# A change to a kernel

A Trainium2 kernel in Tile for eight cores. Each change is traced through the code before it is run; then its result is given, and at the end why.

## The inputs

From the reference program:

~~~python
D_MODEL = 1024
BATCH = 1
SEQ = 512
DEPTH = 2
GRID_W = 64
CTX_LEN = 256
HEAD_DIM = 64
GQA_Q_HEADS = 8
GQA_KV_HEADS = 2
GQA_GROUP = GQA_Q_HEADS // GQA_KV_HEADS
DIFF_HEADS = 4
DIFF_V_DIM = 2 * HEAD_DIM
CONV_CH = 512
CONV_WIDTH = 31
D_FF = -(-8 * D_MODEL // (3 * 256)) * 256
Q_BLOCK = 128
ROPE_THETA = 10000.0
EPS = 1e-6
ATTN_SCALE = HEAD_DIM ** -0.5
GQA_Q_W = GQA_Q_HEADS * HEAD_DIM
GQA_KV_W = GQA_KV_HEADS * HEAD_DIM
DIFF_QK_W = DIFF_HEADS * 2 * HEAD_DIM
DIFF_V_W = DIFF_HEADS * DIFF_V_DIM
CONV_IN_W = 2 * CONV_CH
IN_WIDTHS = (GQA_Q_W, GQA_KV_W, GQA_KV_W, DIFF_QK_W, DIFF_QK_W, DIFF_V_W, CONV_IN_W)
D_IN = sum(IN_WIDTHS)
IN_OFFSETS = tuple(int(v) for v in np.cumsum(IN_WIDTHS)[:-1])
N_BRANCH = 3
kernel_name = "hybrid_gqa_diffattn_conformer_prefix_dit"
~~~

The reference program's inputs, by name, type and shape, before any split over the cores:

~~~text
x: bfloat16 [1, 512, 1024]
c: bfloat16 [1, 1024]
ctx: bfloat16 [1, 256, 1024]
c_ctx: bfloat16 [1024]
w_mod: bfloat16 [2, 1024, 6144]
b_mod: bfloat16 [2, 6144]
g_norm1: bfloat16 [2, 1024]
w_in: bfloat16 [2, 1024, 3328]
w_gate: bfloat16 [2, 1024, 3072]
b_gate: bfloat16 [2, 3072]
g_q_gqa: bfloat16 [2, 64]
g_k_gqa: bfloat16 [2, 64]
g_q_diff: bfloat16 [2, 64]
g_k_diff: bfloat16 [2, 64]
lambda_q1: bfloat16 [2, 64]
lambda_k1: bfloat16 [2, 64]
lambda_q2: bfloat16 [2, 64]
lambda_k2: bfloat16 [2, 64]
g_subln: bfloat16 [2, 128]
w_dw: bfloat16 [2, 31, 512]
b_dw: bfloat16 [2, 512]
g_conv_ln: bfloat16 [2, 512]
b_conv_ln: bfloat16 [2, 512]
w_a: bfloat16 [2, 512, 1024]
w_b: bfloat16 [2, 512, 1024]
w_c: bfloat16 [2, 512, 1024]
w_out: bfloat16 [2, 1024, 1024]
g_norm2: bfloat16 [2, 1024]
w_ffn_in: bfloat16 [2, 1024, 5632]
w_ffn_out: bfloat16 [2, 2816, 1024]
~~~

## The kernel

This version passes the check below. Parts that the changes do not touch are left out, as marked.

~~~python
import math
import ml_dtypes
import numpy as np
from concourse import bass, mybir
AF = mybir.ActivationFunctionType
ALU = mybir.AluOpType
AX = mybir.AxisListType
BF = mybir.dt.bfloat16
F32 = mybir.dt.float32
I32 = mybir.dt.int32
FR = mybir.dt.float32r
G8 = [list(range(8))]
W8 = ("core_a", "core_b", "hbm")
EPS = 1e-6
D = 1024
NT = 768
CT = 256
FF = 2816
FS = 352
def input_shard_spec():
    return {
        "x": (None, None, W8),
# ... lines 23 to 35 left out
def _rope_table():
    t = np.arange(512)
    row, col = (t // 64).astype(np.float32), (t % 64).astype(np.float32)
    inv = (10000.0 ** (-np.arange(16, dtype=np.float32) / 16)).astype(np.float32)
    ang = np.stack([row[:, None] * inv, col[:, None] * inv], axis=1)
    c, s = np.cos(ang), np.sin(ang)
    cc = np.stack([c, c], axis=2).reshape(512, 64)
    ss = np.stack([-s, s], axis=2).reshape(512, 64)
    return np.concatenate([cc, ss], axis=1).astype(np.float32)
def kernel(tc, ins, outs):
    Kernel(tc, ins, outs).run()
class Kernel:
    def __init__(self, tc, ins, outs):
        self.tc, self.nc, self.ins, self.out = tc, tc.nc, ins, outs[0]
        self.cm = None
        self.recent = []
    def open_block(self, name, sems, bufs, skip=0):
        if self.cm is not None:
            self.cm.__exit__(None, None, None)
        self.r = {k: pool.tile(shape, dt, name=f"r_{name}_{k}", **kw) for k, (pool, shape, dt, kw) in bufs.items()}
        self.cm = self.tc.collective(
            replica_groups=G8, shared_outs=[t[:] for t in self.r.values()], sems=sems + skip, stream=name
        )
        self.cc = self.cm.__enter__()
        self.free = list(self.cc.sems)[skip:]
    def close_block(self):
        self.cm.__exit__(None, None, None)
        self.cm = None
    def send(self, *transfers):
        sem = self.free.pop(0)
        tot = 0
        for dst, src, pat, sizes in transfers:
            tot += self.cc.remote_dma_broadcast_einops(dst, src, remote_sem=sem, repeat=pat, sizes=sizes)
        self.cc.wait_inc(sem, tot, acquire=[t[0] for t in transfers])
    def load(self, out, in_, pace=None):
        nc = self.nc
        if pace is not None:
            if len(self.recent) >= pace:
                nc.sync.keepalive_nop([nc.sync.lower_ap(self.recent[-pace])])
            self.recent.append(out)
        nc.sync.dma_start(out=out, in_=in_)
    def fence(self, ap):
        self.nc.sync.keepalive_nop([self.nc.sync.lower_ap(ap)])
    def psA(self):
        return self.pA.tile([128, 2, 512], F32, name="psA", tag="A")
    def psS(self):
        return self.pS.tile([128, 512], F32, name="psS", tag="S")
    def psT(self):
        return self.pS.tile([128, 1024], BF, name="psT", tag="S")
    def warm(self, n):
        ps = self.psS()
        for _ in range(n):
            self.nc.tensor.matmul(ps[:], lhsT=self.idb[:], rhs=self.wsrc[:], start=True, stop=True)
    def rsqrt(self, v, n, eps):
        y = self.sb.tile([128, n], F32, name="rs_y", tag=f"rs_y{n}", bufs=3)
        x = self.sb.tile([128, n], F32, name="rs_x", tag=f"rs_x{n}", bufs=3)
        self.nc.gpsimd.tensor_scalar(out=x[:], in0=v, scalar1=eps, scalar2=None, op0=ALU.add)
        self.nc.gpsimd.tensor_tensor(out=y[:], in0=x[:], in1=self.mhalf[:, 0:n], op=ALU.pow)
        return y
    def run(self):
# ... lines 96 to 101 left out
        ):
            with tc.sbuf_pool(name="p0", bufs=1) as self.ph:
                self.setup()
                list(self.mods(0, [0, 1]))
                self.weights0()
                self.stagger(self.norm_b(0, 0, c, f"sr{c}", f"hT{c}") for c in range(3))
                self.warm(10)
                self.setup2()
                self.project(0)
                att = self.attention(0)
                next(att)
            with tc.sbuf_pool(name="p1", bufs=1, reuse_waits="tile") as self.ph:
                self.recent = []
                self.weights2(0)
                self.tab1 = self.tables(1)
                next(self.tab1)
                self.weights3(0)
                self.weights1()
                self.wmod(1, [0, 1, 2])
                list(att)
                self.ffn_phase(0)
                self.project(1)
                list(self.attention(1))
                self.ffn_phase(1)
    def open_b0(self):
        sb = self.sb
        b = {f"sr{c}": (sb, [128, 8, 2], F32, {"tag": f"sr{c}"}) for c in range(3)}
        b.update({f"hT{c}": (self.ph, [128, 8, CT], FR, {}) for c in range(3)})
        self.open_block("b0", 6, b, skip=40)
    def open_attn(self, l):
        sb = self.sb
        lat = l == 1
        chunks = (1, 2) if lat else (0, 1, 2)
        b = {}
        if not lat:
            b["csr0"] = (sb, [128, 8, 4], F32, {"tag": "csr0"})
        b["csr1"] = (sb, [128, 8, 8], F32, {"tag": "csr1"})
        for c in chunks:
            b[f"og{c}"] = (sb, [128, 4, CT], BF, {"tag": f"og{c}"})
            b[f"od{c}"] = (sb, [128, 8, 128], BF, {"tag": f"od{c}"})
            b[f"oc{c}"] = (sb, [128, 4, CT], BF, {"tag": f"oc{c}"})
        b["sh"] = (sb, [128, 8, 4], BF, {"tag": "sh"})
        self.open_block(f"at{l}", (len(chunks) * 3 + (2 if lat else 3)), b)
    def open_ffn(self, l):
        sb, ph = self.sb, self.ph
        chunks = (1, 2) if l else (0, 1, 2)
        b = {}
        for c in chunks:
            b[f"m{c}"] = (ph, [128, 8, CT], BF, {"tag": f"hT{c}_0"})
            b[f"sr{c}"] = (sb, [128, 8, 2], F32, {"tag": f"sr{c}"})
            b[f"h{c}"] = (ph, [128, 8, CT], BF, {"tag": f"hT{c}_1"})
        for c in chunks[:2]:
            b[f"f{c}"] = (ph, [128, 2, 8, CT], BF, {"tag": "hr", "bufs": 2})
            b[f"fb{c}"] = (ph, [128, 6, CT], BF, {"tag": "hrb", "bufs": 3})
        n = len(chunks) * 3 + 6
        if l:
            b["x1"] = (ph, [128, 8, 2, 128], BF, {"tag": "hT0_0"})
            b["x2"] = (ph, [128, 8, 2, 128], BF, {"tag": "hT0_1"})
            n += 2
        self.open_block(f"ff{l}", n, b)
    def open_next(self):
        sb, ph = self.sb, self.ph
        b = {f"f2{k}": (ph, [128, 8, CT], BF, {"tag": f"hT{k}_1"}) for k in range(2)}
        b["fb2"] = (ph, [128, 6, CT], BF, {"tag": "hrb", "bufs": 3})
        for c in range(3):
            b[f"sr{c}"] = (sb, [128, 8, 2], F32, {"tag": f"sr{c}"})
            b[f"hT{c}"] = (ph, [128, 8, CT], BF, {"tag": f"hT{c}_0"})
        self.open_block("nx", 9, b)
    def shift_send(self, l):
        nc, sb = self.nc, self.sb
        t = sb.tile([128, 2, 2], BF, name=f"shs{l}")
        m = self.mod[l][:, 3, :]
        nc.vector.tensor_copy(t[:, 0], m)
        nc.vector.tensor_tensor(out=t[:, 1], in0=m, in1=t[:, 0], op=ALU.subtract)
        self.sh = self.r["sh"]
        self.send((self.sh[:], t[:].rearrange("p v s -> p (v s)"), "R p f -> S p R f", None))
    def shift_bias(self, l):
# ... lines 179 to 188 left out
        fb = self.fb = self.sb.tile([128, 6, 2], F32, name=f"fb{l}")
# ... lines 190 to 193 left out
    def setup(self):
        nc, sb, ins = self.nc, self.sb, self.ins
# ... lines 196 to 202 left out
        W = self.W = [{}, {}]
        self.idb = sb.tile([128, 128], BF, name="idb")
        load(self.idb[:], idb_d[:, :])
        xin = self.ph.tile([128, 6, 128], BF, name="xin")
        load(xin[:, 0:2, :], ins["ctx"][0].rearrange("(b p) f -> p b f", p=128))
        load(xin[:, 2:6, :], ins["x"][0].rearrange("(b p) f -> p b f", p=128))
        cin = self.ph.tile([16, 128], BF, name="cin")
        load(cin[0:8, :], ins["c"][0].rearrange("(k p) -> k p", p=128))
        load(cin[8:16, :], ins["c_ctx"].rearrange("(k p) -> k p", p=128))
        vrow = self.ph.tile([16, 128], BF, name="vrow")
# ... lines 213 to 215 left out
        self.idf = sb.tile([128, 128], F32, name="idf")
        load(self.idf[:], idf_d[:, :])
        self.wmod(0, [0, 1])
        self.onesb = sb.tile([128, 1], BF, name="onesb")
        nc.vector.memset(self.onesb[:], 1.0)
        onesf = self.ph.tile([128, 192], F32, name="onesf0")
        nc.gpsimd.memset(onesf[:], 0.0)
        nc.gpsimd.memset(onesf[:, 64:192], 1.0)
        self.onesr = sb.tile([128, 128], FR, name="onesr")
        nc.vector.tensor_copy(self.onesr[:], onesf[:, 64:192])
        self.half = sb.tile([128, 2, 128], FR, name="half")
# ... lines 227 to 230 left out
        self.mhalf = sb.tile([128, 10], F32, name="mhalf")
        nc.gpsimd.memset(self.mhalf[:], -0.5)
        self.wsrc = sb.tile([128, 512], BF, name="wsrc")
        nc.vector.memset(self.wsrc[:], 0.0)
        self.mask2 = sb.tile([128, 2], F32, name="mask2")
# ... lines 236 to 238 left out
        self.xf = sb.tile([128, NT], F32, name="xf")
# ... lines 240 to 247 left out
        cth = self.ph.tile([16, 128], F32, name="cth")
        nc.scalar.activation(out=cth[:], in_=cin[:], func=AF.Tanh, scale=0.5)
        csil = self.ph.tile([16, 2, 128], BF, name="csil")
        nc.vector.scalar_tensor_tensor(out=cth[:], in0=cth[:], scalar=1.0, in1=cin[:], op0=ALU.add, op1=ALU.mult)
        nc.vector.tensor_scalar_mul(out=cth[:], in0=cth[:], scalar1=0.5)
        nc.vector.tensor_copy(csil[:, 0], cth[:])
        nc.vector.tensor_tensor(out=csil[:, 1], in0=cth[:], in1=csil[:, 0], op=ALU.subtract)
        self.cT = sb.tile([128, 8, 4], BF, name="cT")
# ... lines 256 to 264 left out
        self.vec = sb.tile([128, 90], F32, name="vec")
        nc.vector.tensor_copy(self.vec[:, 0:16], pv[:, 0:16])
        self.mod = [sb.tile([128, 6, 2], F32, name=f"mod{l}") for l in range(2)]
        self.aa = [sb.tile([128, 2, 2], F32, name=f"aa{l}") for l in range(2)]
        self.gtm = [sb.tile([128, 2, 2], F32, name=f"gtm{l}") for l in range(2)]
    def setup_loads(self):
        nc, sb, ins = self.nc, self.sb, self.ins
# ... lines 272 to 275 left out
        vrow2 = self.ph.tile([6, 128], BF, name="vrow2")
        load(vrow2[0:6, :], ins["b_gate"].rearrange("l (q n) -> (l q) n", q=3)[:, bass.ds(pid * 128, 128)])
        vrow3 = self.ph.tile([68, 2, 64], BF, name="vrow3")
# ... lines 279 to 283 left out
    def setup2(self):
        nc, sb, ins = self.nc, self.sb, self.ins
# ... lines 286 to 288 left out
        gsub = self.ph.tile([128, 2, 128], BF, name="gsub")
        load(gsub[:], ins["g_subln"][:, :].partition_broadcast(128))
        lamt = self.ph.tile([128, 4, 2, 64], BF, name="lamt")
# ... lines 292 to 295 left out
        self.idr = sb.tile([128, 128], FR, name="idr")
        nc.vector.tensor_copy(self.idr[:], self.idf[:])
        self.k0 = sb.tile([64, NT], FR, name="k0")
        self.q0 = sb.tile([64, NT], FR, name="q0")
        self.kd = sb.tile([128, NT], FR, name="kd")
        self.qd = sb.tile([128, 384], FR, name="qd")
        self.vg = sb.tile([128, 6, 64], BF, name="vg")
        self.vd = sb.tile([128, 6, 128], BF, name="vd")
        self.ul = sb.tile([128, 512 + 30], BF, name="ul")
        self.uc = sb.tile([128, 256 + 30], BF, name="uc")
        for t, n in ((self.ul, 512), (self.uc, 256)):
            nc.vector.memset(t[:, 0:15], 0.0)
            nc.vector.memset(t[:, 15 + n :], 0.0)
        self.setup3 = lambda: self._setup3(vrow2, vrow3, gsub, lamt)
    def _setup3(self, vrow2, vrow3, gsub, lamt):
        nc, sb = self.nc, self.sb
# ... lines 312 to 316 left out
        wh = sb.tile([128, 62], F32, name="wh")
        nc.vector.tensor_scalar_mul(out=wh[:], in0=self.vec[:, 28:90], scalar1=0.5)
        id2 = sb.tile([128, 64], F32, name="id2")
        nc.vector.tensor_tensor(out=id2[:], in0=self.idf[:, 0:64], in1=self.idf[:, 64:128], op=ALU.add)
        self.wh, self.id2 = wh, id2
        self.hb = sb.tile([128, 6], F32, name="hb")
        nc.vector.tensor_scalar_mul(out=self.hb[:], in0=self.vec[:, 16:22], scalar1=0.5)
        self.lnh = sb.tile([128, 4], F32, name="lnh")
        nc.vector.tensor_scalar_mul(out=self.lnh[:], in0=self.vec[:, 24:28], scalar1=0.5)
        yield
        self.wd = [self.build_wd(0)]
        yield
        self.gsubs, self.nlam = [], []
        init = [0.8 - 0.6 * math.exp(-0.3 * l) for l in range(2)]
        lp = self.ph.tile([128, 2, 2, 64], F32, name="lp")
        ld = self.ph.tile([128, 2, 2], F32, name="ld")
        for l in range(2):
            gsl = sb.tile([128, 128], F32, name=f"gsl{l}")
            nc.gpsimd.tensor_scalar(out=gsl[:], in0=gsub[:, l, :], scalar1=1.0 - init[l], scalar2=None, op0=ALU.mult)
            self.gsubs.append(gsl)
            for i in range(2):
                nc.gpsimd.tensor_tensor(out=lp[:, l, i], in0=lamt[:, 2 * i, l], in1=lamt[:, 2 * i + 1, l], op=ALU.mult)
        yield
        nc.vector.tensor_reduce(
# ... lines 341 to 343 left out
        for l in range(2):
            nl = sb.tile([128, 1], F32, name=f"nl{l}")
            nc.gpsimd.tensor_tensor(out=nl[:], in0=ld[:, l, 1:2], in1=ld[:, l, 0:1], op=ALU.subtract)
            nc.gpsimd.tensor_scalar(out=nl[:], in0=nl[:], scalar1=-init[l], scalar2=None, op0=ALU.add)
            self.nlam.append(nl)
    def wmod(self, l, qs):
        W = self.W[l].setdefault("mod", {})
        src = self.ins["w_mod"][l].rearrange("(k p) (q n) -> q p k n", p=128, q=6)
        for q in qs:
            W[q] = self.ph.tile([128, 8, 128], BF, name=f"wmod{l}_{q}", tag="wst", bufs=4 if l == 0 else 3)
            self.load(W[q][:], src[q][:, :, bass.ds(self.spid * 128, 128)], pace=3)
    def win_cols(self, l):
        win = self.ins["w_in"][l].rearrange("(k p) n -> p k n", p=128)
        p, sh, skv = self.spid, self.spid // 2, self.spid // 4
        col = lambda o, n: win[:, :, bass.ds(o, n)]
        return {
            "gq": col(p * 64, 64),
# ... lines 361 to 368 left out
    def gate_cols(self, l):
        wg = self.ins["w_gate"][l].rearrange("(k p) (q n) -> q p k n", p=128, q=3)
        return [wg[q][:, :, bass.ds(self.spid * 128, 128)] for q in range(3)]
    def weights0(self):
        nc, w, ph = self.nc, self.W[0], self.ph
        w["qkv"] = ph.tile([128, 8, 448], FR, name="wqkv0")
        w["dq"] = ph.tile([128, 8, 128], FR, name="wdq0")
        w["cv"] = ph.tile([128, 8, 128], FR, name="wcv0")
        w["g"] = ph.tile([128, 3, 8, 128], FR, name="wg0")
        c = self.win_cols(0)
        def stage(dst, *srcs):
            st = ph.tile([128, 8, 128], BF, name="wst", tag="wst", bufs=4)
            o = 0
            for s in srcs:
                n = s.shape[-1]
                self.load(st[:, :, o : o + n], s, pace=3)
                o += n
            return lambda: nc.scalar.copy(dst, st[:, :, 0:o])
        via = lambda *a: stage(*a)()
        q = w["qkv"]
        via(q[:, :, 0:128], c["gq"], c["gk"])
# ... lines 390 to 394 left out
        self.cast_cv = stage(w["cv"][:], c["ca"], c["cg"])
        self.cast_g = lambda: [stage(w["g"][:, i], s) for i, s in enumerate(self.gate_cols(0))]
    def weights1(self):
        w, ph = self.W[1], self.ph
        w["qkv"] = ph.tile([128, 8, 448], BF, name="wqkv1")
        w["dq"] = ph.tile([128, 8, 128], BF, name="wdq1")
        w["cv"] = ph.tile([128, 8, 128], BF, name="wcv1")
        w["g"] = ph.tile([128, 3, 8, 128], BF, name="wg1")
        c = self.win_cols(1)
        o = 0
        for nm in ("gq", "gk", "dk", "gv", "dv"):
            n = c[nm].shape[-1]
            self.load(w["qkv"][:, :, o : o + n], c[nm], pace=2)
            o += n
    def weights1b(self):
        w, c = self.W[1], self.win_cols(1)
        self.load(w["dq"][:], c["dq"], pace=1)
        self.load(w["cv"][:, :, 0:64], c["ca"], pace=1)
        self.load(w["cv"][:, :, 64:128], c["cg"], pace=1)
    def weights1c(self):
        w = self.W[1]
        for i, s in enumerate(self.gate_cols(1)):
            self.load(w["g"][:, i], s, pace=3)
    def weights2(self, l):
        w, ins = self.W[l], self.ins
        for nm in ("w_a", "w_b", "w_c"):
            t = w[nm] = self.ph.tile([128, 4, 128], BF, name=f"{nm}{l}", tag=nm)
            if nm == "w_b":
                self.load(t[:], ins[nm][l].rearrange("(h p) n -> p h n", p=128), pace=3)
            else:
                src = ins[nm][l].rearrange("(R a b) n -> a R b n", R=8, a=4)
                for a in range(4):
                    self.load(t[:, a, :], src[a], pace=3)
        w["out"] = self.ph.tile([128, 8, 128], BF, name=f"wout{l}", tag="wout")
        self.load(w["out"][:], ins["w_out"][l].rearrange("(k p) n -> p k n", p=128), pace=3)
    def weights3(self, l):
        w, ins = self.W[l], self.ins
        fin = ins["w_ffn_in"][l].rearrange("(k p) n -> p k n", p=128)
        w["fi"] = self.ph.tile([128, 8, 2, FS], BF, name=f"wfi{l}", tag="wfi")
        self.load(w["fi"][:, :, 0, :], fin[:, :, bass.ds(self.spid * FS, FS)], pace=3)
        self.load(w["fi"][:, :, 1, :], fin[:, :, bass.ds(self.spid * FS + FF, FS)], pace=3)
        w["fo"] = self.ph.tile([128, 8, 2, 128], BF, name=f"wfo{l}", tag="wfo")
        w["fo2"] = self.ph.tile([128, 6, 128], BF, name=f"wfo2{l}", tag="wfo2")
# ... lines 438 to 443 left out
    def tables(self, l):
        nc, sb, ph = self.nc, self.sb, self.ph
        rr = ph.tile([128, 6, 128], F32, name="rr", tag="mm", bufs=2)
        gg = ph.tile([128, 2, 4, 64], F32, name="gg", tag="mm", bufs=2)
        gb = ph.tile([128, 4, 64], BF, name="gb", tag="gb")
# ... lines 449 to 458 left out
            nc.vector.tensor_scalar_mul(out=gs[:, i], in0=gb[:, i], scalar1=0.125 if i in (0, 3) else 1.0)
        gv = gs.rearrange("p i (a h f) -> p (i a) h f", h=2, f=16)
        gw = gsw.rearrange("p i (a h f) -> p (i a) h f", h=2, f=16)
        for h in range(2):
            nc.vector.tensor_copy(gw[:, :, h, :], gv[:, :, 1 - h, :])
        CG = sb.tile([128, 2, 10, 64], F32, name=f"CG{l}", tag="CG")
        SG = sb.tile([128, 2, 10, 64], F32, name=f"SG{l}", tag="SG")
        GC = sb.tile([128, 10, 64], F32, name=f"GC{l}", tag="GC")
        self.CG, self.SG, self.GC = CG, SG, GC
        tys = (0, 1, 2, 2)
        Gv = GC[:, 0:8, :].rearrange("p (b h) d -> p b h d", b=2)
        for hd, ty in enumerate(tys):
            nc.vector.tensor_copy(Gv[:, :, hd, :], gs[:, ty, :].unsqueeze(1).to_broadcast([128, 2, 64]))
        nc.vector.tensor_copy(GC[:, 8:10, :], gs[:, 3, :].unsqueeze(1).to_broadcast([128, 2, 64]))
        yield
        for T, o, g in ((CG, 0, gs), (SG, 64, gsw)):
            for c in range(2):
                tab = rt[:, 2 * c : 2 * c + 2, o : o + 64]
                Tv = T[:, c, 0:8, :].rearrange("p (b h) d -> p b h d", b=2)
                for hd, ty in enumerate(tys):
                    nc.vector.tensor_tensor(
                        out=Tv[:, :, hd, :], in0=tab, in1=g[:, ty, :].unsqueeze(1).to_broadcast([128, 2, 64]), op=ALU.mult
                    )
                nc.vector.tensor_tensor(
                    out=T[:, c, 8:10, :],
                    in0=rtd[:, c, o : o + 64].unsqueeze(1).to_broadcast([128, 2, 64]),
                    in1=g[:, 3, :].unsqueeze(1).to_broadcast([128, 2, 64]),
                    op=ALU.mult,
                )
                yield
    def build_wd(self, l):
        wd = self.sb.tile([128, 31, 64], BF, name=f"wd{l}", tag="wd")
        self.nc.vector.tensor_tensor(
            out=wd[:],
            in0=self.id2[:].unsqueeze(1).to_broadcast([128, 31, 64]),
            in1=self.wh[:, l * 31 : (l + 1) * 31].unsqueeze(2).to_broadcast([128, 31, 64]),
            op=ALU.mult,
        )
        return wd
    def mods(self, l, qs):
        nc = self.nc
        q0, n = qs[0], len(qs)
        pm = self.psS()
        for i, q in enumerate(qs):
            for k in range(8):
                nc.tensor.matmul(
                    pm[:, 4 * i : 4 * i + 4], lhsT=self.W[l]["mod"][q][:, k, :], rhs=self.cT[:, k, :], start=(k == 0), stop=(k == 7)
                )
        yield
        m = self.mod[l]
        mv = m[:, q0 : q0 + n, :]
        pv = pm[:, 0 : 4 * n].rearrange("p (q v s) -> p q v s", v=2, s=2)
        nc.vector.tensor_tensor(
            out=mv, in0=pv[:, :, 0, :], in1=self.vec[:, l * 6 + q0 : l * 6 + q0 + n].unsqueeze(2).to_broadcast([128, n, 2]), op=ALU.add
        )
        nc.vector.tensor_tensor(out=mv, in0=pv[:, :, 1, :], in1=mv, op=ALU.add)
        if 1 in qs:
            self.scale_col(l, 0)
        if 4 in qs:
            self.scale_col(l, 1)
        for i, q in ((0, 2), (1, 5)):
            if q in qs:
                nc.vector.tensor_scalar_mul(out=self.gtm[l][:, i, :], in0=m[:, q, :], scalar1=0.5)
        yield
    def scale_col(self, l, i):
        nc = self.nc
        nc.vector.tensor_scalar(
            out=self.aa[l][:, i, :],
            in0=self.mod[l][:, 1 + 3 * i, :],
            scalar1=1.0,
            scalar2=self.vec[:, 12 + 2 * i + l : 13 + 2 * i + l],
            op0=ALU.add,
            op1=ALU.mult,
        )
    def norm_a(self, i, c, key):
        nc, sb = self.nc, self.sb
        xs = self.xf[:, c * CT : (c + 1) * CT]
        sq = sb.tile([128, CT], BF, name="sq", tag="sq", bufs=2)
        nc.scalar.activation(out=sq[:], in_=xs, func=AF.Square, scale=1.0 / 32)
        ps = self.psS()
        for b in range(2):
            nc.tensor.matmul(ps[:, b : b + 1], lhsT=sq[:, b * 128 : (b + 1) * 128], rhs=self.onesb[:], start=True, stop=True)
        st = sb.tile([128, 2], F32, name="st", tag="st", bufs=3)
        nc.vector.tensor_copy(st[:], ps[:, 0:2])
        self.send((self.r[key][:], st[:], "R p f -> S p R f", None))
    def norm_b(self, l, i, c, key, dst):
        nc, sb = self.nc, self.sb
        s = 1 if c == 0 else 0
        xs = self.xf[:, c * CT : (c + 1) * CT]
        ss = sb.tile([128, 2], F32, name="ss", tag="ss", bufs=3)
        nc.vector.tensor_reduce(out=ss[:], in_=self.r[key][:].rearrange("p r b -> p b r"), axis=AX.X, op=ALU.add)
        rs = self.rsqrt(ss[:], 2, EPS)
        yield
        dg = sb.tile([128, 2, 128], FR, name="dg", tag="dg", bufs=2)
        for b in range(2):
            nc.vector.tensor_scalar(out=dg[:, b], in0=self.idf[:], scalar1=rs[:, b : b + 1], scalar2=None, op0=ALU.mult)
        pb = self.psS()
        nc.tensor.matmul(pb[:, 0:CT], lhsT=self.onesr[:], rhs=dg[:].rearrange("p b t -> p (b t)"), start=True, stop=True)
        yield
        hf = sb.tile([128, CT], F32, name="hf", tag="hf")
        nc.vector.scalar_tensor_tensor(
            out=hf[:], in0=xs, scalar=self.aa[l][:, i, s : s + 1], in1=pb[:, 0:CT], op0=ALU.mult, op1=ALU.mult
        )
        wide = l == 0 and i == 0
        ho = sb.tile([128, CT], FR if wide else BF, name="ho", tag="ho", bufs=3)
        nc.vector.tensor_scalar(out=ho[:], in0=hf[:], scalar1=self.mod[l][:, 3 * i, s : s + 1], scalar2=None, op0=ALU.add)
        self.send((self.r[dst][:], ho[:], "R p f -> S p R f", None))
        yield
    def stagger(self, gens, warm=0):
        gens = list(gens)
        n = len(gens)
        for t in range(n + 2):
            if warm:
                self.warm(warm)
            for i in range(n - 1, -1, -1):
                if 0 <= t - i < 3:
                    next(gens[i])
    def qkv_mm(self, l, c, hT, queries):
        nc, sb, ph, w = self.nc, self.sb, self.ph, self.W[l]
        ps = self.psA()
        for b in range(2):
            lt = lambda k: hT[:, k, b * 128 : (b + 1) * 128]
            for k in range(8):
                nc.tensor.matmul(
# ... lines 583 to 589 left out
        if queries:
            n = 10
            if l == 0:
                hq = ph.tile([128, 8, 128], FR, name="hq", tag="hq")
# ... lines 594 to 603 left out
    def qkv_post(self, l, c, ps, n):
        nc, sb, ph = self.nc, self.sb, self.ph
        pf = ps[:].rearrange("p a b -> p (a b)")
        pq = pf[:, 0 : n * 64]
        d3 = lambda a: a.rearrange("p (n d) -> p n d", d=64)
        sc = ph.tile([128, 3, 640], F32, name="sc", tag="hr", bufs=2)
        nc.scalar.activation(out=sc[:, 0, 0 : n * 64], in_=pq, func=AF.Square, scale=0.125)
# ... lines 611 to 613 left out
        ss = sb.tile([128, n], F32, name="qss", tag=f"qss{n}", bufs=2)
# ... lines 615 to 617 left out
        xn = sc[:, 0, 0 : n * 64]
        nc.vector.tensor_tensor(out=d3(xn), in0=d3(pq), in1=rs[:].unsqueeze(2).to_broadcast([128, n, 64]), op=ALU.mult)
        mm = ph.tile([128, 2, 640], FR, name="mm", tag="mm", bufs=2)
        m1, t2 = mm[:, 0], mm[:, 1]
        tab = self.GC[:] if c == 0 else self.CG[:, c - 1]
        nc.vector.tensor_tensor(out=d3(m1[:, 0 : n * 64]), in0=d3(xn), in1=tab[:, 0:n, :], op=ALU.mult)
        parts = [m1]
        if c:
            v = lambda a: a.rearrange("p (g h f) -> p g h f", h=2, f=16)
            sg = self.SG[:, c - 1].rearrange("p n d -> p (n d)")
            for h in range(2):
                nc.vector.tensor_tensor(
                    out=v(t2[:, 0 : n * 64])[:, :, h, :],
                    in0=v(xn)[:, :, 1 - h, :],
                    in1=v(sg[:, 0 : n * 64])[:, :, h, :],
                    op=ALU.mult,
                )
            parts.append(t2)
        yield parts
    def qkv_tr(self, l, c, parts, queries):
# ... lines 638 to 652 left out
    def conv_in(self, l, c, hT):
        nc, sb, w = self.nc, self.sb, self.W[l]
        ps = self.psS()
        for k in range(8):
            nc.tensor.matmul(ps[:, 0:CT], lhsT=w["cv"][:, k, :], rhs=hT[:, k, :], start=(k == 0), stop=(k == 7))
        tg = sb.tile([64, CT], F32, name="cvt", tag="cvt")
# ... lines 659 to 661 left out
        for h in range(2):
            nc.vector.scalar_tensor_tensor(
                out=u[64 * h : 64 * h + 64, o : o + CT], in0=tg[:], scalar=1.0, in1=ps[0:64, 0:CT], op0=ALU.add, op1=ALU.mult
            )
    def conv_unit(self, l, lat):
        nc, sb = self.nc, self.sb
        u = self.ul if lat else self.uc
        hs = 256 if lat else 128
        nb = hs // 128
        wd = self.wd[l]
        ps = [self.psS(), self.psS()]
        for tt in range(16):
            for r in range(2):
# ... lines 675 to 677 left out
                for h in range(2):
                    nc.tensor.matmul(
                        ps[r][64 * h : 64 * h + 64, 0:hs],
                        lhsT=wd[64 * r : 64 * r + 64, t, :],
                        rhs=u[64 * r : 64 * r + 64, h * hs + t : h * hs + t + hs],
                        start=(tt == 0),
# ... lines 684 to 686 left out
        y = sb.tile([128, 2, hs], F32, name="cy", tag=f"cy{int(lat)}")
# ... lines 688 to 697 left out
        st = sb.tile([128, 2 * n], F32, name="cst", tag="cst", bufs=2)
# ... lines 699 to 704 left out
        ss = sb.tile([128, 2, n], F32, name="css", tag="css", bufs=2)
# ... lines 706 to 708 left out
        var = sb.tile([128, n], F32, name="cvar", tag="cvar", bufs=2)
        nc.gpsimd.tensor_tensor(out=var[:], in0=ss[:, 0], in1=ss[:, 0], op=ALU.mult)
        nc.gpsimd.tensor_tensor(out=var[:], in0=ss[:, 1], in1=var[:], op=ALU.subtract)
        nc.gpsimd.tensor_scalar(out=var[:], in0=var[:], scalar1=0.0, scalar2=None, op0=ALU.max)
        rs = self.rsqrt(var[:], n, EPS)
        rm = sb.tile([128, n], F32, name="crm", tag="crm", bufs=2)
        nc.gpsimd.tensor_tensor(out=rm[:], in0=ss[:, 0], in1=rs[:], op=ALU.mult)
        yield 1
        yield 1
        pb = self.psS()[:].rearrange("p (v t) -> p v t", v=2)
        for v, sc in enumerate((rs, rm)):
            if v:
                yield 1
            dg = sb.tile([128, 4, 128], FR, name="cdg", tag="cdg")
            for j in range(n):
                nc.vector.tensor_scalar(out=dg[:, (j % 2) * nb + j // 2], in0=self.idf[:], scalar1=sc[:, j : j + 1], scalar2=None, op0=ALU.mult)
            for h in range(2):
                nc.tensor.matmul(
# ... lines 727 to 733 left out
        z = sb.tile([128, hs], F32, name="cz", tag="cz")
        gl, bl = self.lnh[:, l : l + 1], self.lnh[:, 2 + l : 3 + l]
        nc.vector.scalar_tensor_tensor(out=z[:], in0=y[:, 0], scalar=gl, in1=pb[:, 0, 0:hs], op0=ALU.mult, op1=ALU.mult)
        nc.vector.scalar_tensor_tensor(out=z[:], in0=pb[:, 1, 0:hs], scalar=gl, in1=z[:], op0=ALU.mult, op1=ALU.subtract)
        th = sb.tile([128, hs], F32, name="cth2", tag="cth2")
        nc.scalar.activation(out=th[:], in_=z[:], func=AF.Tanh, scale=-1.0, bias=bl)
        nc.scalar.activation(out=z[:], in_=z[:], func=AF.Identity, scale=-1.0, bias=bl)
        yield 1
        o = sb.tile([128, hs], BF, name="co", tag="co", bufs=2)
        nc.vector.scalar_tensor_tensor(out=o[:], in0=th[:], scalar=1.0, in1=z[:], op0=ALU.add, op1=ALU.mult)
        pat = "R (a b) f -> S (R b) a f"
        if lat:
# ... lines 746 to 750 left out
    def score(self, q, k, nkey):
        nc, sb = self.nc, self.sb
        ps = self.psA()
        pf = ps[:].rearrange("p a b -> p (a b)")
        for s0 in range(0, nkey, 512):
            s1 = min(nkey, s0 + 512)
            nc.tensor.matmul(pf[:, s0:s1], lhsT=q, rhs=k[:, s0:s1], start=True, stop=True)
        return pf[:, 0:nkey]
    def rowmax(self, pf):
        mx = self.sb.tile([128, 1], F32, name="mx", tag="mx", bufs=4)
        self.nc.vector.reduce_max(mx[:], pf, axis=AX.X, negate=True)
        return mx
    def expo(self, pf, mx, p):
        sm = self.sb.tile([128, 1], F32, name="sm", tag="sm", bufs=4)
        self.nc.scalar.activation(out=p, in_=pf, func=AF.Exp, bias=mx[:], accum_out=sm[:])
        return sm
    def recip(self, sm):
        r = self.sb.tile([128, 1], F32, name="rc", tag="rc", bufs=4)
        self.nc.vector.reciprocal(r[:], sm[:])
        return r
    def flip(self, p, nk):
        pt = self.psT()
        for t in range(nk):
            self.nc.tensor.transpose(pt[:, t * 128 : (t + 1) * 128], p[:, t * 128 : (t + 1) * 128], self.idb[:])
        return pt
    def unflip(self, pt, nk):
        h = nk // 2
        a = self.sb.tile([128, 3, 128], BF, name="pTa", tag="pTa", bufs=2)
        b = self.sb.tile([128, 3, 128], BF, name="pTb", tag="pTb", bufs=2)
        v = pt[:].rearrange("p (n t) -> p n t", t=128)
        self.nc.vector.tensor_copy(a[:, 0:h], v[:, 0:h])
        self.nc.scalar.copy(b[:, 0:h], v[:, h : 2 * h])
        return [a[:, t] for t in range(h)] + [b[:, t] for t in range(h)]
    def gqa_unit(self, l, c, b):
        nc, sb = self.nc, self.sb
# ... lines 786 to 792 left out
        p = sb.tile([128, NT], BF, name="pe", tag="pe", bufs=3)
        sm = self.expo(pf, mx, p[:, 0:n])
        yield
        r = self.recip(sm)
        nc.vector.tensor_scalar(out=p[:, 0:n], in0=p[:, 0:n], scalar1=r[:], scalar2=None, op0=ALU.mult)
        yield
        pt = self.flip(p, nk)
# ... lines 800 to 808 left out
        if b == 1:
            ogs = sb.tile([64, CT], BF, name="ogs", tag="ogs", bufs=2)
# ... lines 811 to 813 left out
    def diff_unit(self, l, c, m):
        nc, sb = self.nc, self.sb
# ... lines 816 to 822 left out
        if m == 0:
            self.pp[c] = self.ph.tile([128, 2, NT], F32, name="pp", tag="hr", bufs=2)
# ... lines 825 to 828 left out
        if m == 0:
            nc.scalar.activation(out=pp[:, 0, 0:n], in_=pp[:, 0, 0:n], func=AF.Copy, scale=r[:])
            while True:
                yield
        nc.vector.tensor_tensor(out=r[:], in0=r[:], in1=self.nlam[l][:], op=ALU.mult)
        p = sb.tile([128, NT], BF, name="pe", tag="pe", bufs=3)
        nc.vector.scalar_tensor_tensor(
            out=p[:, 0:n], in0=pp[:, 1, 0:n], scalar=r[:], in1=pp[:, 0, 0:n], op0=ALU.mult, op1=ALU.add
        )
        yield
# ... lines 839 to 845 left out
        sq = sb.tile([128, 128], F32, name="dsq", tag="dsq", bufs=2)
        ss = sb.tile([128, 1], F32, name="dss", tag="dss", bufs=2)
# ... lines 848 to 850 left out
        db = sb.tile([128, 128], BF, name="db", tag="db", bufs=2)
        nc.vector.scalar_tensor_tensor(out=db[:], in0=po[:, 0:128], scalar=rs[:], in1=self.gsubs[l][:], op0=ALU.mult, op1=ALU.mult)
        pt = self.psT()
        nc.tensor.transpose(pt[:, 0:128], db[:], self.idb[:])
        ods = sb.tile([128, 128], BF, name="ods", tag="ods", bufs=2)
# ... lines 856 to 858 left out
    def attention(self, l):
        chunks = (1, 2) if l else (0, 1, 2)
        self.pp = {}
        units = []
        for c in chunks:
            units += [self.diff_unit(l, c, 0), self.diff_unit(l, c, 1), self.gqa_unit(l, c, 0), self.gqa_unit(l, c, 1)]
        fill = list(self.fillers)
        conv = {}
        if not l:
            conv[3] = self.conv_unit(l, False)
        if l:
            active = [self.cv]
        else:
            active = [self.conv_unit(l, True)]
            next(active[0])
        step = lambda i: next(units[i]) if 0 <= i < len(units) else None
        pend = iter(())
        mods = [] if l else [(1, [0, 1, 2])]
        step(0)
        self.ro = self.r
        self.mg = {}
        early = {15: 0, 16: 1} if l == 0 else {12: 1}
        for j in range(len(units) + 5):
# ... lines 882 to 889 left out
            if j in conv:
                active.append(conv[j])
                next(conv[j])
            for cv in active:
                next(cv, 0)
            if j in early:
                if j + 1 == len(units) + 5:
                    for cv in active:
                        for _ in cv:
                            pass
                self.merge(l, early[j])
            for _ in range(2 if not l else 1):
                if fill:
                    fill.pop(0)()
            if l == 0 and j == 3:
                assert not fill
                yield
            next(pend, None)
            if j == (11 if l == 0 else 8):
                self.shift_bias(l)
            if mods and j >= 12:
                pend = self.mods(*mods.pop(0))
                next(pend)
        for cv in active:
            for _ in cv:
                pass
        for f in fill:
            f()
        next(pend, None)
        for m in mods:
            list(self.mods(*m))
    def gate(self, l, c, q, hT):
        nc, w = self.nc, self.W[l]
        if q == 0:
            self.tg[c] = self.sb.tile([128, 3, CT], F32, name=f"tg{c}", tag=f"tg{c}")
        ps = self.psS()
        for k in range(8):
            nc.tensor.matmul(ps[:, 0:CT], lhsT=w["g"][:, q, k, :], rhs=hT[:, k, :], start=(k == 0), stop=(k == 7))
        nc.scalar.activation(
            out=self.tg[c][:, q, :], in_=ps[:, 0:CT], func=AF.Tanh, scale=0.5, bias=self.hb[:, l * 3 + q : l * 3 + q + 1]
        )
    def merge(self, l, c):
        nc, sb, w, tg = self.nc, self.sb, self.W[l], self.tg[c]
# ... lines 933 to 937 left out
        for q, (nm, src) in enumerate(srcs):
# ... lines 939 to 941 left out
            nc.vector.scalar_tensor_tensor(
                out=tg[:, q], in0=tg[:, q, :], scalar=1.0, in1=ps[:, 0:CT], op0=ALU.add, op1=ALU.mult
            )
        nc.vector.tensor_tensor(out=tg[:, 0], in0=tg[:, 0], in1=tg[:, 1], op=ALU.add)
        mg = self.mg[c] = sb.tile([128, CT], BF, name="mg", tag="mg", bufs=2)
        nc.vector.tensor_tensor(out=mg[:], in0=tg[:, 0], in1=tg[:, 2], op=ALU.add)
    def merge_send(self, c):
        self.send((self.r[f"m{c}"][:], self.mg[c][:], "R p f -> S p R f", None))
    def out_proj(self, l, c):
        nc, w = self.nc, self.W[l]
        mr = self.r[f"m{c}"]
        ps = self.psS()
        for k in range(8):
            nc.tensor.matmul(ps[:, 0:CT], lhsT=w["out"][:, k, :], rhs=mr[:, k, :], start=(k == 0), stop=(k == 7))
        return ps
    def residual(self, l, i, c, ps):
        nc = self.nc
        s = 1 if c == 0 else 0
        xs = self.xf[:, c * CT : (c + 1) * CT]
        nc.vector.scalar_tensor_tensor(
            out=xs, in0=ps[:, 0:CT], scalar=self.gtm[l][:, i, s : s + 1], in1=xs, op0=ALU.mult, op1=ALU.add
        )
    def scaled(self, l, c):
        nc, sb = self.nc, self.sb
        s = 1 if c == 0 else 0
        ho = sb.tile([128, CT], BF, name="ho", tag="ho", bufs=3)
        nc.vector.tensor_scalar(
            out=ho[:], in0=self.xf[:, c * CT : (c + 1) * CT], scalar1=self.aa[l][:, 1, s : s + 1], scalar2=None, op0=ALU.mult
        )
        self.send((self.r[f"h{c}"][:], ho[:], "R p f -> S p R f", None))
    def spread(self, c, sr):
        nc, sb = self.nc, self.sb
        ss = sb.tile([128, 2], F32, name="ss", tag="ss", bufs=3)
        nc.vector.tensor_reduce(out=ss[:], in_=sr[:].rearrange("p r b -> p b r"), axis=AX.X, op=ALU.add)
        rs = self.rsqrt(ss[:], 2, EPS)
        yield
        dg = sb.tile([128, 2, 128], FR, name="dg", tag="dg", bufs=2)
        for b in range(2):
            nc.vector.tensor_scalar(out=dg[:, b], in0=self.idf[:], scalar1=rs[:, b : b + 1], scalar2=None, op0=ALU.mult)
        yield
        pb = self.psS()
        nc.tensor.matmul(pb[:, 0:CT], lhsT=self.onesr[:], rhs=dg[:].rearrange("p b t -> p (b t)"), start=True, stop=True)
        rb = self.rb[c] = sb.tile([128, CT], F32, name=f"rb{c}", tag=("GC", "hf", "cz")[c])
        nc.scalar.copy(rb[:], pb[:, 0:CT])
        yield
    def ffn_in(self, l, c, hT, hook):
        nc, sb, w = self.nc, self.sb, self.W[l]
        s = 1 if c == 0 else 0
        hid = sb.tile([128, 3, CT], BF, name="hid", tag="hid", bufs=2)
        for j in range(3):
            n = 128 if j < 2 else 96
            ps = self.psS()[:].rearrange("p (g t) -> p g t", g=2)
            for g in range(2):
                for k in range(8):
                    nc.tensor.matmul(
                        ps[0:n, g, :], lhsT=w["fi"][:, k, g, j * 128 : j * 128 + n], rhs=hT[:, k, :], start=(k == 0), stop=(k == 7)
                    )
            next(hook, None)
            ft = sb.tile([128, 2, CT], F32, name="ft", tag="CG" if self.nft % 2 else "SG")
            self.nft += 1
            nc.vector.tensor_tensor(
                out=ft[0:n], in0=ps[0:n], in1=self.rb[c][0:n].unsqueeze(1).to_broadcast([n, 2, CT]), op=ALU.mult
            )
            nc.scalar.activation(out=ft[0:n, 0], in_=ft[0:n, 0], func=AF.Identity, bias=self.fb[0:n, 2 * j, s : s + 1])
            th = self.ph.tile([128, CT], F32, name="fth", tag="fth", bufs=2)
            nc.scalar.activation(out=th[0:n], in_=ft[0:n, 0], func=AF.Tanh, scale=0.5)
            self.flush()
            self.pend.append((l, c, j, n, s, ft, th, hid))
        return hid
    def flush(self):
        nc = self.nc
        while self.pend:
            l, c, j, n, s, ft, th, hid = self.pend.pop(0)
            t = self.ph.tile([128, CT], F32, name="fs", tag="fs")
            nc.vector.scalar_tensor_tensor(out=t[0:n], in0=th[0:n], scalar=1.0, in1=ft[0:n, 0], op0=ALU.add, op1=ALU.mult)
            nc.vector.scalar_tensor_tensor(
                out=hid[0:n, j], in0=ft[0:n, 1], scalar=self.fb[0:n, 2 * j + 1, s : s + 1], in1=t[0:n], op0=ALU.add, op1=ALU.mult
            )
            if j < 2:
                self.send((self.fpart(c, j), hid[:, j, :], "R p f -> S p R f", None))
            else:
                self.send((self.r[f"fb{c}"][:], hid[0:96, 2, :], "R (a b) f -> S (R b) a f", {"a": 6}))
    def fpart(self, c, k):
        return self.r["f20" if k == 0 else "f21"][:] if "f20" in self.r else self.r[f"f{c}"][:, k]
    def ffn_out(self, l, c, hr, hr2):
        return list(self.ffn_out_steps(l, c, hr, hr2))[-1]
    def ffn_out_steps(self, l, c, hr, hr2):
        nc, w = self.nc, self.W[l]
        ps = self.psS()
        n = 0
        for k in range(2):
            for r in range(8):
                nc.tensor.matmul(ps[:, 0:CT], lhsT=w["fo"][:, r, k, :], rhs=hr[k][:, r, :], start=(n == 0), stop=False)
                n += 1
        yield
        for a in range(6):
            nc.tensor.matmul(ps[:, 0:CT], lhsT=w["fo2"][:, a, :], rhs=hr2[:, a, :], start=False, stop=(a == 5))
        yield ps
    def finish(self, c):
        nc, sb = self.nc, self.sb
        xb = sb.tile([128, CT], BF, name="xb", tag="sq", bufs=2)
        nc.scalar.copy(xb[:], self.xf[:, c * CT : (c + 1) * CT])
        pt = self.psT()
        for b in range(2):
            nc.tensor.transpose(pt[:, b * 128 : (b + 1) * 128], xb[:, b * 128 : (b + 1) * 128], self.idb[:])
        xo = sb.tile([128, 2, 128], BF, name="xo", tag="mg", bufs=2)
        nc.vector.tensor_copy(xo[:].rearrange("p b f -> p (b f)"), pt[:, 0:CT])
        xr = self.r[f"x{c}"]
        self.send((xr[:], xo[:], "R p b f -> S p R b f", None))
        self.xr = getattr(self, "xr", {})
        self.xr[c] = xr
    def store(self, c):
        nc = self.nc
        for b in range(2):
            t0 = (c - 1) * CT + b * 128
            xo = self.ph.tile([128, 8, 128], BF, name="xrow", tag="wst", bufs=3)
            nc.vector.tensor_copy(xo[:], self.xr[c][:, :, b, :])
            nc.sync.dma_start(out=self.out[0, t0 : t0 + 128, :], in_=xo[:].rearrange("p r f -> p (r f)"))
    def project(self, l):
        hT = {c: self.r[f"hT{c}"] for c in range(3)}
        self.tg = {}
        q = lambda c: not (l == 1 and c == 0)
        first = l == 0
        post, parts = {}, {}
        def mm(c):
            post[c] = self.qkv_post(l, c, *self.qkv_mm(l, c, hT[c], q(c)))
        def post_a(c):
            next(post[c])
        def post_b(c):
            parts[c] = next(post[c])
        tr = lambda c: self.qkv_tr(l, c, parts[c], q(c))
        cin = lambda c: self.conv_in(l, c, hT[c])
        gate = lambda c, i: self.gate(l, c, i, hT[c])
        gl = [(c, i) for c in ((0, 1, 2) if first else (1, 2)) for i in range(3)]
        def g():
            gate(*gl.pop(0))
        mm(0)
        if first:
            list(self.tab0)
            post_a(0)
            s3 = self.setup3()
            mm(1)
# ... lines 1084 to 1088 left out
            cin(0)
            self.warm(6)
            mm(2)
            for f in casts:
# ... lines 1093 to 1102 left out
            cin(1)
            cin(2)
            self.open_attn(l)
            self.warm(4)
            tr(2)
            list(s3)
            list(self.mods(0, [2, 3, 4, 5]))
            self.shift_send(0)
        else:
            post_a(0)
            mm(1)
            post_b(0)
            post_a(1)
            mm(2)
            tr(0)
            post_b(1)
            post_a(2)
            self.fence(hT[2][:])
            self.weights1c()
            self.wmod(1, [3, 4, 5])
            self.weights2(1)
            self.weights3(1)
            cin(1)
            cin(2)
            tr(1)
            post_b(2)
            self.cv = self.conv_unit(1, True)
            next(self.cv)
            next(self.cv)
            self.open_attn(l)
            g()
            tr(2)
        self.fillers = [lambda c=c, i=i: gate(c, i) for c, i in gl]
        if not first:
            self.fillers[2:2] = [lambda: list(self.mods(1, [3, 4, 5])), lambda: self.shift_send(1)]
    def ffn_phase(self, l):
        chunks = (1, 2) if l else (0, 1, 2)
        self.open_ffn(l)
        for c in chunks:
            if c not in self.mg:
                self.merge(l, c)
            self.merge_send(c)
        ps = {}
        prev = None
        def close(c):
            self.residual(l, 0, c, ps[c])
            self.scaled(l, c)
            self.norm_a(1, c, f"sr{c}")
        for c in chunks:
            self.warm(8 if prev is None else 2)
            ps[c] = self.out_proj(l, c)
            if prev is not None:
                close(prev)
            prev = c
        close(prev)
        if l == 0:
            self.fence(self.r["h2"][:])
            self.weights1b()
        hid, f = {}, {}
        self.rb = {}
        self.pend, self.nft = [], 0
        sp = [self.spread(c, self.r[f"sr{c}"]) for c in chunks]
        next(sp[0])
        next(sp[0])
        def steps():
            for i, g in enumerate(sp):
                next(g)
                if i + 1 < len(sp):
                    next(sp[i + 1])
                    next(sp[i + 1])
                yield
        hook = steps()
        hn = {c: self.r[f"h{c}"] for c in chunks}
        for c in chunks:
            hid[c] = self.ffn_in(l, c, hn[c], hook)
            if c:
                self.flush()
            f[c] = [self.fpart(c, k) for k in range(2)], self.r[f"fb{c}"]
            if c == 1 and l == 0:
                self.open_next()
        if l == 0:
            self.fence(self.r["fb2"][:])
            ps[0] = self.ffn_out(l, 0, *f[0])
            self.residual(l, 1, 0, ps[0])
            ps[1] = self.ffn_out(l, 1, *f[1])
            self.norm_a(0, 0, "sr0")
            self.residual(l, 1, 1, ps[1])
            last = self.ffn_out_steps(l, 2, *f[2])
            next(last)
            self.norm_a(0, 1, "sr1")
            nb = [self.norm_b(1, 0, c, f"sr{c}", f"hT{c}") for c in range(3)]
            next(nb[0])
            ps[2] = next(last)
            next(nb[0])
            self.residual(l, 1, 2, ps[2])
            next(nb[1])
            next(nb[0])
            self.norm_a(0, 2, "sr2")
            next(nb[1])
            next(nb[1])
            self.warm(4)
            next(nb[2])
            self.warm(4)
            next(nb[2])
            next(nb[2])
            self.wd.append(self.build_wd(1))
            list(self.tab1)
        else:
            for c in chunks:
                ps[c] = self.ffn_out(l, c, *f[c])
                self.residual(l, 1, c, ps[c])
                self.finish(c)
                if c == 1:
                    self.warm(4)
            for c in chunks:
                self.store(c)
            self.close_block()
~~~

## The check

Each version is built for the chip and then run in the instruction-level simulator with its race detector on. The run must end, and the outputs must be finite and agree with the reference within bounds. A version can fail by a data race, a semaphore race, a deadlock, NaN or inf, wrong values, a read of memory that it has not written, or a refusal by the build. The simulator fills memory that was never written with NaN and refuses most reads of bytes that still belong to an earlier tile. Tile gives a tile its slot at its first write; tiles of one tag take their slots in the order in which the code first writes them, while other ready work may be reordered; a deadlock over slots is found when the kernel is built.

## Change 1, to the kernel above

~~~diff
--- before.py
+++ after.py
@@ -486,6 +486,18 @@
                     op=ALU.mult,
                 )
                 yield
+    def side_work(self):
+        wd = self.sb.tile([128, 31, 64], BF, name="wd1", tag="wd")
+        self.wd.append(wd)
+        for a, b in ((0, 11), (11, 21), (21, 31)):
+            self.nc.vector.tensor_tensor(
+                out=wd[:, a:b],
+                in0=self.id2[:].unsqueeze(1).to_broadcast([128, b - a, 64]),
+                in1=self.wh[:, 31 + a : 31 + b].unsqueeze(2).to_broadcast([128, b - a, 64]),
+                op=ALU.mult,
+            )
+            yield
+        yield from self.tab1
     def build_wd(self, l):
         wd = self.sb.tile([128, 31, 64], BF, name=f"wd{l}", tag="wd")
         self.nc.vector.tensor_tensor(
@@ -997,8 +1009,7 @@
                         ps[0:n, g, :], lhsT=w["fi"][:, k, g, j * 128 : j * 128 + n], rhs=hT[:, k, :], start=(k == 0), stop=(k == 7)
                     )
             next(hook, None)
-            ft = sb.tile([128, 2, CT], F32, name="ft", tag="CG" if self.nft % 2 else "SG")
-            self.nft += 1
+            ft = self.ph.tile([128, 2, CT], F32, name="ft", tag="wst", bufs=3)
             nc.vector.tensor_tensor(
                 out=ft[0:n], in0=ps[0:n], in1=self.rb[c][0:n].unsqueeze(1).to_broadcast([n, 2, CT]), op=ALU.mult
             )
@@ -1007,6 +1018,8 @@
             nc.scalar.activation(out=th[0:n], in_=ft[0:n, 0], func=AF.Tanh, scale=0.5)
             self.flush()
             self.pend.append((l, c, j, n, s, ft, th, hid))
+            if c < 2:
+                next(self.side, None)
         return hid
     def flush(self):
         nc = self.nc
@@ -1033,7 +1046,7 @@
             for r in range(8):
                 nc.tensor.matmul(ps[:, 0:CT], lhsT=w["fo"][:, r, k, :], rhs=hr[k][:, r, :], start=(n == 0), stop=False)
                 n += 1
-        yield
+            yield
         for a in range(6):
             nc.tensor.matmul(ps[:, 0:CT], lhsT=w["fo2"][:, a, :], rhs=hr2[:, a, :], start=False, stop=(a == 5))
         yield ps
@@ -1041,6 +1054,7 @@
         nc, sb = self.nc, self.sb
         xb = sb.tile([128, CT], BF, name="xb", tag="sq", bufs=2)
         nc.scalar.copy(xb[:], self.xf[:, c * CT : (c + 1) * CT])
+        yield
         pt = self.psT()
         for b in range(2):
             nc.tensor.transpose(pt[:, b * 128 : (b + 1) * 128], xb[:, b * 128 : (b + 1) * 128], self.idb[:])
@@ -1050,6 +1064,7 @@
         self.send((xr[:], xo[:], "R p b f -> S p R b f", None))
         self.xr = getattr(self, "xr", {})
         self.xr[c] = xr
+        yield
     def store(self, c):
         nc = self.nc
         for b in range(2):
@@ -1130,11 +1145,11 @@
             next(self.cv)
             next(self.cv)
             self.open_attn(l)
+            list(self.mods(1, [3, 4, 5]))
+            self.shift_send(1)
             g()
             tr(2)
         self.fillers = [lambda c=c, i=i: gate(c, i) for c, i in gl]
-        if not first:
-            self.fillers[2:2] = [lambda: list(self.mods(1, [3, 4, 5])), lambda: self.shift_send(1)]
     def ffn_phase(self, l):
         chunks = (1, 2) if l else (0, 1, 2)
         self.open_ffn(l)
@@ -1160,10 +1175,13 @@
             self.weights1b()
         hid, f = {}, {}
         self.rb = {}
-        self.pend, self.nft = [], 0
+        self.pend = []
         sp = [self.spread(c, self.r[f"sr{c}"]) for c in chunks]
+        self.side = iter(()) if l else self.side_work()
         next(sp[0])
+        next(self.side, None)
         next(sp[0])
+        next(self.side, None)
         def steps():
             for i, g in enumerate(sp):
                 next(g)
@@ -1180,6 +1198,8 @@
             f[c] = [self.fpart(c, k) for k in range(2)], self.r[f"fb{c}"]
             if c == 1 and l == 0:
                 self.open_next()
+        for _ in self.side:
+            pass
         if l == 0:
             self.fence(self.r["fb2"][:])
             ps[0] = self.ffn_out(l, 0, *f[0])
@@ -1188,6 +1208,7 @@
             self.norm_a(0, 0, "sr0")
             self.residual(l, 1, 1, ps[1])
             last = self.ffn_out_steps(l, 2, *f[2])
+            next(last)
             next(last)
             self.norm_a(0, 1, "sr1")
             nb = [self.norm_b(1, 0, c, f"sr{c}", f"hT{c}") for c in range(3)]
@@ -1205,15 +1226,19 @@
             self.warm(4)
             next(nb[2])
             next(nb[2])
-            self.wd.append(self.build_wd(1))
-            list(self.tab1)
         else:
-            for c in chunks:
-                ps[c] = self.ffn_out(l, c, *f[c])
-                self.residual(l, 1, c, ps[c])
-                self.finish(c)
-                if c == 1:
-                    self.warm(4)
+            ps[1] = self.ffn_out(l, 1, *f[1])
+            self.residual(l, 1, 1, ps[1])
+            fin = {c: self.finish(c) for c in chunks}
+            next(fin[1])
+            last = self.ffn_out_steps(l, 2, *f[2])
+            next(last)
+            next(fin[1])
+            next(last)
+            ps[2] = next(last)
+            self.residual(l, 1, 2, ps[2])
+            next(fin[2])
+            next(fin[2])
             for c in chunks:
                 self.store(c)
             self.close_block()
~~~

### Trace

1. The hunks, in order.
- `side_work`: new generator. It writes tile `wd1` (tag `wd`) in three DVE slices, then runs the rest of `tab1` (tags `GC`, `CG`, `SG`, and `gg` in tag `mm`).
- `ffn_in`: `ft` moves from `sb` tags `CG`/`SG` to `ph` tag `wst`, bufs=3, and `nft` goes. After each j with c < 2, `side` is stepped.
- `ffn_out_steps`: the `yield` moves into the `for k` loop.
- `finish`: becomes a generator with two yields.
- `project(1)`: `mods(1, [3, 4, 5])` and `shift_send(1)` move from the fillers to just after `open_attn`.
- `ffn_phase`: sets up `side`, steps it twice, drains it after the chunk loop, gives `last` an extra `next`, drops the tail `build_wd`/`tab1`, and interleaves the layer 1 tail.

2. `wd1` contents. Slices 0:11, 11:21 and 21:31 cover all 31 taps. `self.wh[:, 31 + a : 31 + b]` covers 31..61, which is what `l * 31 : (l + 1) * 31` gives for l=1. The operands are SBUF tiles on VectorE, broadcast as in `build_wd`. `wd0` is read by layer 0's conv units, which `attention(0)` exhausts before `ffn_phase(0)`, so the `wd` slot comes free without needing anything later. `self.wd.append(wd)` runs at the first step of `side`, long before `conv_unit(1, True)` takes `self.wd[l]`.

3. Step count of `side`. Three yields come from `wd`. The rest of `tab1` prints one yield after `GC` and four in the T/c loops. Part of `tables` (449 to 458) is left out. In the kernel as given, `rb0` uses tag `GC` before `list(self.tab1)` and `ft` uses `CG`/`SG` before it, so the first `next(self.tab1)` must stop ahead of those writes. That makes 8 yields. The calls are two before the chunk loop, three in c=0 and three in c=1, so 8. Any residue is drained by `for _ in self.side`, before `project(1)` reads the tables.

4. Does `GC1` collide with `rb0`? `spread` gives `rb[0]` the tag `GC`. Its write comes from `next(hook, None)` at c=0, j=0. Side call 3 (j=0) writes the last `wd` slice. Call 4 (j=1) writes `GC1`. But `ft` at j=2 still reads `self.rb[c][0:n]`, later in code than the `GC1` write. With one slot, `GC1` must wait until `rb0` is released, which is after the j=2 multiply, and both are VectorE work. Is that a cycle? The j=2 multiply needs its `psS` matmuls, `rb0` and a `wst` slot, none of which need `GC1`. Order within the tag is kept (`rb0`, then `GC1`), and other ready work may pass the blocked copies. The j=2 multiply is therefore placed first, and the `GC1` copies follow its release. `CG1` and `SG1` do not read `GC1`. No cycle, provided blocked work does not hold its engine's whole order, as the stated Tile rule allows.

5. `CG` and `SG`. With `ft` gone from these tags, their previous holders are the layer 0 tables, last read by `qkv_post` in `project(0)`. The next readers are in `project(1)`. In tag `mm`, `rr` is simply read earlier than before, and `gg` is written and read earlier. Layer 1's `rb1` and `rb2` use `hf` and `cz`, so they never queue behind `GC1`.

6. Tag `wst` in p1. `ft` is 2*256*4 = 2048 bytes per partition, `wmod` is 8*128*2 = 2048 and `xrow` is 2048, all with bufs=3; the tag does not grow. The order is mod0..2, nine `ft`, mod3..5, six `ft`, four `xrow`.
- First trips: `ft1` takes mod0's slot, whose matmuls ended inside `attention(0)`.
- Third trip: `ft3` follows mod2. `weights1b` runs `load(..., pace=1)`, and by the printed loads `recent[-1]` is mod2, so a sync nop behind `fence(self.r["h2"][:])` also touches mod2.

7. Can that nop close a loop? `ft3` waits for sync, sync waits for `h2`, and `h2` waits for every core's `scaled(0, 2)`. `scaled` comes from `close(prev)`, ahead of `ffn_in` in code, and needs `out_proj(2)` and `xf`. It does not need any `ft`. The edge costs time only.

8. Middle and last trips of `ft`. At each j the new `ft` is written, then `flush` ends the previous one, so two are live at most; from c=0, j=2 to c=1, j=0 it is likewise two of three. Layer 0's last `ft` is ended by `if c: self.flush()`. For their slots, the wmod 3..5 loads wait for those VectorE reads. Later paced nops: `weights2(1)` touches mod3..5 right after their loads, ahead of layer 1's `ft`. `store` comes after all layer 1 flushes. Rows 96..127 of the third `ft` stay unwritten, but every access uses `[0:n]`.

9. `mods(1, [3, 4, 5])` earlier. The weights are loaded by `self.wmod(1, [3, 4, 5])`, a few lines before; the sync queue ahead of them holds `fence(hT[2][:])` and `weights1c`, which need nothing from these matmuls. PE may stall, but `hT[2]` was already needed by `mm(2)`. `pm` is one tag-S tile, released by its own two VectorE additions. The conv generator may hold two S tiles (its yields are partly left out); the old filler also ran beside it. The matmul groups run one after another in `pm`, in disjoint columns, so a later `start` clears bits of finished columns but not their data: the Trainium skill's PSUM page says `first_mm` clears bits only.

10. `shift_send(1)`. Does `self.r["sh"]` exist? `self.open_attn(l)` stands directly above and creates it. The block asks for 2*3 + 2 = 8 semaphores: `csr1`, six branch transfers and `sh`. Moving `sh` to the first `free.pop(0)` permutes which transfer gets which, identically on all cores, and each transfer keeps its own. `mod[1][:, 3]` is written by `list(self.mods(...))` on the line before. `shift_bias(1)` runs at j == 8, after it. Fillers shrink from seven to five gates, done by about j = 4, ahead of `early = {12: 1}`.

11. `ffn_out_steps` now yields after k=0, after k=1, then `ps`. `ffn_out` takes the last item. Layer 0 calls `next(last)` twice and then `ps[2] = next(last)`, the third: correct. Layer 1 does the same around `next(fin[1])`. Accumulation starts only at n == 0 and stops at a == 5; the transposes of `finish(1)` go to another S tile, and two live tiles do not share a bank, so the open group is undisturbed.

12. `finish` order. `residual(1, 1, 1)` precedes the first `next(fin[1])`, which copies `xf`; the second transposes, sends and sets `self.xr[1]`. `fin[2]` is stepped twice after `residual(1, 1, 2)`. Both are complete before `store`. Semaphores for `ff1`: 6 + 6 + 2 = 14, all sends still made once. The dropped `warm(4)` wrote only a scratch tile.

13. Weighing. Nothing found leads to wrong data or an uninitialised read. The riskiest new access is the `GC1` write placed before `rb0`'s last reader; it is closed by that reader, `in1=self.rb[c][0:n]`, depending on nothing from the tables, so it can be placed first. The residual risk is a slot deadlock at build. The forecast is a pass.

Verdict before the run: it passes the check (chance of passing: 83 in 100).

### Result

The version deadlocked.

~~~text
concourse.bass_interp.DeadlockException: Deadlock detected!
Tile GC1_1868 (needed by I-1869, InstTensorCopy from kernel.py::471) is waiting for a slot of tag 'GC' of pool 'sb' (bufs=1); all of that tag's slots are held by rb0_1803.
Tile psS_2025 (needed by I-2026, InstMatmult from kernel.py::1008) is waiting for a slot of tag 'S' of pool 'pS' (bufs=4); all of that tag's slots are held by psS_1874, psS_1911, psS_1943, psS_1975.
If the tiles on a line above must be live at the same time, raise bufs= for their tag or give some of them another tag.
Core 0, ins I-1870, InstTensorCopy from kernel.py::471 deadlocked waiting for instruction I-1869, InstTensorCopy from kernel.py::471 to start in instruction I-1870
Core 0, ins I-1871, InstTensorCopy from kernel.py::471 deadlocked waiting for instruction I-1870, InstTensorCopy from kernel.py::471 to start in instruction I-1871
Core 0, ins I-1873, InstTensorCopy from kernel.py::472 deadlocked waiting for instruction I-1872, InstTensorCopy from kernel.py::471 to start in instruction I-1873
Core 0, ins I-1896, InstTensorTensor from kernel.py::1013 deadlocked waiting for instruction I-1873, InstTensorCopy from kernel.py::472 to start in instruction I-1896
Core 0, ins I-1897, InstActivation from kernel.py::1016 deadlocked waiting for instruction I-1896, InstTensorTensor from kernel.py::1013 to complete in instruction I-1897
Core 0, ins I-1899, InstActivation from kernel.py::1018 deadlocked waiting for instruction I-1896, InstTensorTensor from kernel.py::1013 to complete in instruction I-1899
Core 0, ins I-1899, InstActivation from kernel.py::1018 deadlocked waiting for instruction I-1897, InstActivation from kernel.py::1016 to complete in instruction I-1899
Core 0, ins I-1901, InstTensorScalarPtr from kernel.py::1029 deadlocked waiting for instruction I-1896, InstTensorTensor from kernel.py::1013 to start in instruction I-1901
Core 0, ins I-1902, InstTensorScalarPtr from kernels/tile_own_0f6b
~~~

## Trying a fix

The first line of the message names `GC1_1868`, waiting for the one slot of tag `GC` that `rb0_1803` holds. Step 4 met this pair and dismissed it. The added `next(self.side, None)` at c=0, j=1 emits the five `GC1` copies, I-1869 to I-1873, before the j=2 multiply, I-1896, still reads `rb0`. The message has I-1896 waiting for I-1873 to start: VectorE keeps its order, so the slot's last reader stands behind the write that needs the slot. The four held `psS` tiles are those of j=2 and later multiplies, all stuck behind it. The message is cut at I-1902. A repair must give `rb0` a slot that `side` never writes. Tag `cth2` has the size and lifetime of `cz`, which `rb2` borrows already. `hf`, `cz`, `CG`, `SG` and `wd` show no such pair at printed places.

~~~diff
--- before.py
+++ after.py
@@ -994,5 +994,5 @@
         pb = self.psS()
         nc.tensor.matmul(pb[:, 0:CT], lhsT=self.onesr[:], rhs=dg[:].rearrange("p b t -> p (b t)"), start=True, stop=True)
-        rb = self.rb[c] = sb.tile([128, CT], F32, name=f"rb{c}", tag=("GC", "hf", "cz")[c])
+        rb = self.rb[c] = sb.tile([128, CT], F32, name=f"rb{c}", tag=("cth2", "hf", "cz")[c])
         nc.scalar.copy(rb[:], pb[:, 0:CT])
         yield
~~~

`GC1` now waits only for layer 0's table, last read in `project(0)`. `rb0` follows the `th` tiles of layer 0's conv units, which `attention(0)` exhausts, and is released before layer 1's conv unit writes `cth2`. Both are 256 fp32 values per partition, 1024 bytes, so the pool does not grow. What remains is a second fault that the deadlock hid, in the `wst` rotation or the earlier `mods(1, [3, 4, 5])`; neither shows a cycle, so a pass is likely. Chance of passing: 87 in 100.

The patched version passed the check.

The run confirms that with `rb0` off tag `GC` the check passes; it was not run on a chip. The patch cures the fault and keeps the whole change. At printed places the only waits it adds are those for the slot of `cth2`, each on work that stands earlier in the code. That no left-out line uses `cth2` in this phase was assumed. "A repair must give `rb0` a slot that `side` never writes" is too strong: stepping `side` to its `GC` copies only after the c=0, j=2 multiply is another place to mend.

## Why change 1 failed

The deciding rule comes from the message's start-to-start lines: here a VectorE instruction does not pass an earlier one that is blocked on a slot. The j=2 multiply shares no data with the `GC` copies, so what holds it behind them is engine order. Before the change `list(self.tab1)` ran after every layer 0 `ft` multiply, so the last reader of `rb0` always came first.

On a chip. The build stops while the instructions are being ordered, so no program exists and nothing reaches a chip.

The trace in hindsight. Step 4 went wrong. It named the right pair and the right last reader, and then wrote "The j=2 multiply is therefore placed first". That turned a statement that other ready work may be reordered into a promise that this multiply would overtake the blocked copies, both on VectorE. It even named its own condition, "provided blocked work does not hold its engine's whole order", and closed on it unchecked.

Step 13 repeated the error by calling this access closed by that same reader. Step 3's count of calls and step 4's placing of the copies at call 4 hold. The patched version keeps the rest of the change and passes, so under the check no other part of it failed.

To carry over. When work that first-writes a tile is moved earlier on an engine that keeps its order, as VectorE does here, check every use of the tile whose slot it takes: none may stand behind that write on the write's engine, nor wait for work that does. Do not count on the scheduler to let a later reader on that engine overtake the blocked write.
